# Regrouping of on-chip pools between the query/key projection phase and the sample-attention phase

A Trainium2 kernel in Tile, reviewed for correctness before it was run.

## The reference

~~~python
import math
import jax, jax.numpy as jnp
from jax import lax
import numpy as np
D_MODEL = 2048
BATCH = 1
SEQ = 1024
DEPTH = 1
DEC_BATCH = 8
DEC_SEQ = 16
PAST_LEN = 1024
CHUNK = 64
Q_BLOCK = 128
D_MIX = D_MODEL
D_POOL = D_MIX // 2
POOL_WINDOWS = (2, 4, 8, 16)
N_POOL_GROUPS = len(POOL_WINDOWS)
POOL_GROUP = D_POOL // N_POOL_GROUPS
POOL_HIST = max(POOL_WINDOWS) - 1
N_HEADS = 8
D_NOPE = 128
D_ROPE = 64
D_V = 128
D_MLA = N_HEADS * D_V
Q_RANK = D_MODEL // 4
KV_RANK = D_MODEL // 8
D_PLE = 256
ROPE_THETA = 10000.0
EPS = 1e-6
ATTN_SCALE = (D_NOPE + D_ROPE) ** -0.5
NEG_INF = -1e30
D_IN = 2 * D_POOL + Q_RANK + KV_RANK + D_ROPE + D_MLA
SPLIT_IDX = (D_POOL, 2 * D_POOL, 2 * D_POOL + Q_RANK, 2 * D_POOL + Q_RANK + KV_RANK,
             2 * D_POOL + Q_RANK + KV_RANK + D_ROPE)
kernel_name = 'hymba_pool_mla_streaming_step'
def rms_norm(x, g):
    xf = x.astype(jnp.float32)
    y = xf * lax.rsqrt(jnp.mean(xf * xf, axis=-1, keepdims=True) + EPS)
    return (y * g.astype(jnp.float32)).astype(x.dtype)
def rope_angles(pos):
    inv = ROPE_THETA ** (-(jnp.arange(0, D_ROPE, 2, dtype=jnp.float32) / D_ROPE))
    ang = pos.astype(jnp.float32)[:, None] * inv[None, :]
    return jnp.cos(ang), jnp.sin(ang)
def apply_rope(x, cos, sin):
    xf = x.astype(jnp.float32)
    x1, x2 = xf[..., :D_ROPE // 2], xf[..., D_ROPE // 2:]
    return jnp.concatenate([x1 * cos - x2 * sin, x2 * cos + x1 * sin], axis=-1).astype(x.dtype)
def multiscale_pool(u_hist, u, pos0, w_pool, pool_scale):
    B, T, C = u.shape
    ucat = jnp.concatenate([u_hist, u], axis=1).astype(jnp.float32)
    cs = jnp.concatenate([jnp.zeros((B, 1, C), jnp.float32), jnp.cumsum(ucat, axis=1)], axis=1)
    end = cs[:, POOL_HIST + 1:]
    pos = pos0 + jnp.arange(T)
    means = []
    for gi, w in enumerate(POOL_WINDOWS):
        sl = slice(gi * POOL_GROUP, (gi + 1) * POOL_GROUP)
        start = cs[:, POOL_HIST + 1 - w:POOL_HIST + 1 - w + T, sl]
        cnt = jnp.minimum(pos + 1, w).astype(jnp.float32)[None, :, None]
        means.append((end[..., sl] - start) / cnt)
    d = (jnp.concatenate(means, axis=-1) - u.astype(jnp.float32)).astype(u.dtype)
    d = d.reshape(B, T, N_POOL_GROUPS, POOL_GROUP)
    out = jnp.einsum('btgc,gcd->btgd', d, w_pool).reshape(B, T, C)
    return out * pool_scale
def chunk_causal_attention(q_nope, q_rope, k_nope, k_rope, v, q_pos, k_pos):
    B, T, H, _ = q_nope.shape
    blk = Q_BLOCK if T % Q_BLOCK == 0 else T
    nb = T // blk
    k_chunk = k_pos // CHUNK
    def to_blocks(a):
        return jnp.moveaxis(a.reshape((B, nb, blk) + a.shape[2:]), 1, 0)
    def one_block(args):
        qn, qr, qp = args
        s = (jnp.einsum('bqhd,bkhd->bhqk', qn, k_nope).astype(jnp.float32)
             + jnp.einsum('bqhr,bkr->bhqk', qr, k_rope).astype(jnp.float32)) * ATTN_SCALE
        mask = k_chunk[None, :] <= (qp // CHUNK)[:, None]
        s = jnp.where(mask[None, None], s, NEG_INF)
        pr = jax.nn.softmax(s, axis=-1).astype(v.dtype)
        return jnp.einsum('bhqk,bkhd->bqhd', pr, v)
    out = lax.map(one_block, (to_blocks(q_nope), to_blocks(q_rope), q_pos.reshape(nb, blk)))
    return jnp.moveaxis(out, 0, 1).reshape(B, T, H, D_V)
def hybrid_layer(x, p, pool_hist, ckv_hist, krope_hist, norm_g, w_in, q_norm_g, w_uq, kv_norm_g,
                 w_ukv, q_nope_g, q_rope_g, k_nope_g, k_rope_g, w_pool, pool_scale, w_out,
                 ple_norm_g, w_ple_gate, b_ple_gate, w_ple):
    B, T, _ = x.shape
    pos0 = ckv_hist.shape[1]
    xn = rms_norm(x, norm_g)
    u, g_pool, c_q, c_kv, k_r, g_mla = jnp.split(xn @ w_in, SPLIT_IDX, axis=-1)
    pool_out = multiscale_pool(pool_hist, u, pos0, w_pool, pool_scale) * jax.nn.silu(g_pool)
    new_pool = jnp.concatenate([pool_hist, u], axis=1)[:, -POOL_HIST:]
    q_pos = pos0 + jnp.arange(T)
    cos, sin = rope_angles(q_pos)
    q = (rms_norm(c_q, q_norm_g) @ w_uq).reshape(B, T, N_HEADS, D_NOPE + D_ROPE)
    q_nope = rms_norm(q[..., :D_NOPE], q_nope_g)
    q_rope = apply_rope(rms_norm(q[..., D_NOPE:], q_rope_g), cos[:, None], sin[:, None])
    ckv_new = rms_norm(c_kv, kv_norm_g)
    krope_new = apply_rope(rms_norm(k_r, k_rope_g), cos, sin)
    ckv_all = jnp.concatenate([ckv_hist, ckv_new], axis=1)
    krope_all = jnp.concatenate([krope_hist, krope_new], axis=1)
    S = ckv_all.shape[1]
    kv = (ckv_all @ w_ukv).reshape(B, S, N_HEADS, D_NOPE + D_V)
    k_nope = rms_norm(kv[..., :D_NOPE], k_nope_g)
    v = kv[..., D_NOPE:]
    attn = chunk_causal_attention(q_nope, q_rope, k_nope, krope_all, v, q_pos, jnp.arange(S))
    mla_out = attn.reshape(B, T, D_MLA) * jax.nn.silu(g_mla)
    h = x + jnp.concatenate([pool_out, mla_out], axis=-1) @ w_out
    gate = jax.nn.sigmoid(rms_norm(h, ple_norm_g) @ w_ple_gate + b_ple_gate)
    y = h + gate * (p @ w_ple)
    return y, ckv_new, krope_new, new_pool
def setup_inputs(seed: int = 0) -> dict:
    key = jax.random.key(seed)
    ks = jax.random.split(key, 32)
    f32 = jnp.float32
    def nrm(k, shape, scale=1.0):
        return jax.random.normal(k, shape, f32) * scale
    def gain(k, n):
        return 1.0 + 0.1 * jax.random.normal(k, (DEPTH, n), f32)
    return {
        'x_prompt': nrm(ks[0], (BATCH, SEQ, D_MODEL)),
        'x_sample': nrm(ks[1], (DEC_BATCH, DEC_SEQ, D_MODEL)),
        'cache_ckv': nrm(ks[2], (DEPTH, DEC_BATCH, PAST_LEN, KV_RANK)),
        'cache_krope': nrm(ks[3], (DEPTH, DEC_BATCH, PAST_LEN, D_ROPE)),
        'state_pool': nrm(ks[4], (DEPTH, DEC_BATCH, POOL_HIST, D_POOL)),
        'p_prompt': nrm(ks[5], (DEPTH, BATCH, SEQ, D_PLE)),
        'p_sample': nrm(ks[6], (DEPTH, DEC_BATCH, DEC_SEQ, D_PLE)),
        'norm_g': gain(ks[7], D_MODEL),
        'w_in': nrm(ks[8], (DEPTH, D_MODEL, D_IN), D_MODEL ** -0.5),
        'q_norm_g': gain(ks[9], Q_RANK),
        'w_uq': nrm(ks[10], (DEPTH, Q_RANK, N_HEADS * (D_NOPE + D_ROPE)), Q_RANK ** -0.5),
        'kv_norm_g': gain(ks[11], KV_RANK),
        'w_ukv': nrm(ks[12], (DEPTH, KV_RANK, N_HEADS * (D_NOPE + D_V)), KV_RANK ** -0.5),
        'q_nope_g': gain(ks[13], D_NOPE),
        'q_rope_g': gain(ks[14], D_ROPE),
        'k_nope_g': gain(ks[15], D_NOPE),
        'k_rope_g': gain(ks[16], D_ROPE),
        'w_pool': nrm(ks[17], (DEPTH, N_POOL_GROUPS, POOL_GROUP, POOL_GROUP), POOL_GROUP ** -0.5),
        'pool_scale': gain(ks[18], D_POOL),
        'w_out': nrm(ks[19], (DEPTH, D_MIX, D_MODEL), D_MIX ** -0.5),
        'ple_norm_g': gain(ks[20], D_MODEL),
        'w_ple_gate': nrm(ks[21], (DEPTH, D_MODEL, D_MODEL), D_MODEL ** -0.5),
        'b_ple_gate': nrm(ks[22], (DEPTH, D_MODEL), 0.01),
        'w_ple': nrm(ks[23], (DEPTH, D_PLE, D_MODEL), D_PLE ** -0.5),
    }
def reference(x_prompt, x_sample, cache_ckv, cache_krope, state_pool, p_prompt, p_sample,
              norm_g, w_in, q_norm_g, w_uq, kv_norm_g, w_ukv, q_nope_g, q_rope_g, k_nope_g,
              k_rope_g, w_pool, pool_scale, w_out, ple_norm_g, w_ple_gate, b_ple_gate, w_ple):
    yp, ys = x_prompt, x_sample
    B, dt = x_prompt.shape[0], x_prompt.dtype
    ckv_p, kr_p, pool_p, ckv_s, kr_s, pool_s = [], [], [], [], [], []
    for i in range(DEPTH):
        w = (norm_g[i], w_in[i], q_norm_g[i], w_uq[i], kv_norm_g[i], w_ukv[i], q_nope_g[i],
             q_rope_g[i], k_nope_g[i], k_rope_g[i], w_pool[i], pool_scale[i], w_out[i],
             ple_norm_g[i], w_ple_gate[i], b_ple_gate[i], w_ple[i])
        yp, c1, k1, s1 = hybrid_layer(
            yp, p_prompt[i], jnp.zeros((B, POOL_HIST, D_POOL), dt),
            jnp.zeros((B, 0, KV_RANK), dt), jnp.zeros((B, 0, D_ROPE), dt), *w)
        ys, c2, k2, s2 = hybrid_layer(ys, p_sample[i], state_pool[i], cache_ckv[i], cache_krope[i], *w)
        ckv_p.append(c1); kr_p.append(k1); pool_p.append(s1)
        ckv_s.append(c2); kr_s.append(k2); pool_s.append(s2)
    return (yp, ys, jnp.stack(ckv_p), jnp.stack(kr_p), jnp.stack(pool_p),
            jnp.stack(ckv_s), jnp.stack(kr_s), jnp.stack(pool_s))
_drawn_inputs = setup_inputs
def setup_inputs(seed=0):
    import zlib
    import numpy as np
    out = dict(_drawn_inputs(seed))
    spreads = {}
    factors = {'cache_ckv': 3.057,
     'cache_krope': 5.722,
     'q_norm_g': 8.0,
     'q_nope_g': 8.0,
     'q_rope_g': 8.0,
     'k_nope_g': 8.0,
     'ple_norm_g': 3.262,
     'b_ple_gate': 53.412}
    for name, (base, spread) in spreads.items():
        noise = np.random.default_rng([zlib.crc32(name.encode()), seed]).standard_normal(out[name].shape)
        drawn = base * np.exp(spread * noise) if base else spread * noise
        out[name] = __import__('jax').numpy.asarray(drawn.astype(out[name].dtype))
    for name, factor in factors.items():
        out[name] = (out[name] * factor).astype(out[name].dtype)
    return out
~~~

## The kernel before

This version passed the check below.

Parts that the change does not touch are left out, as marked.

~~~python
from contextlib import ExitStack
import concourse.bass as bass
from concourse import mybir
F32 = mybir.dt.float32
F32R = mybir.dt.float32r
I32 = mybir.dt.int32
AF = mybir.ActivationFunctionType
ALU = mybir.AluOpType
AX = mybir.AxisListType
PSUM = bass.MemoryType.PSUM
DRAM = bass.MemoryType.DRAM
D = 2048
SEQ = 1024
NB = 8
NS = 16
NTOK = SEQ + NB * NS
P = 128
KT = D // P
TB = 384
NT = NTOK // TB
HIST = 15
H = 8
DN = 128
DR = 64
QR = 512
KVR = 256
EPS = 1e-6
SCALE = (DN + DR) ** -0.5
NEG = -1e30
RSQRT_SEED = 1597463007.0
WKC = 4
GAINS = (("norm_g", KT), ("ple_norm_g", KT), ("q_norm_g", 4), ("kv_norm_g", 2), ("b_ple_gate", KT), ("pool_scale", 8),
         ("q_nope_g", 1), ("k_nope_g", 1))
class K:
# ... lines 35 to 46 left out
    def t(self, pool, shape, tag, dt=F32, **kw):
        return pool.tile(shape, dt, tag=tag, name=self.name(tag), **kw)
    def split(self, hi, lo, src, scale=None, eng=None):
        nc = self.nc
        eng = eng or nc.vector
        if scale is None:
            nc.scalar.activation(hi, src, AF.Copy)
            eng.tensor_tensor(lo, src, hi, ALU.subtract)
# ... lines 55 to 71 left out
    def spread(self, pool, ps, out, r):
# ... lines 73 to 78 left out
        nc.scalar.activation(out[:], ps[:, :n * P], AF.Copy)
def load_w(k, wp, src, chunks=range(KT // WKC), scales=None, bufs=5):
    nc = k.nc
    out = {}
    for c in chunks:
# ... lines 84 to 86 left out
        lo = k.t(wp, [P, WKC, P], "wl", F32R, bufs=bufs)
        if scales is None:
            k.split(hi[:], lo[:], raw[:])
        else:
# ... lines 91 to 100 left out
def phase1(k, sc):
    tc, nc, io = k.tc, k.nc, k.io
    es, left = ExitStack(), ExitStack()
    ap = [left.enter_context(tc.tile_pool(name="p1a", bufs=1, reuse_waits="tile")),
          es.enter_context(tc.tile_pool(name="p1b", bufs=1, side="right", reuse_waits="tile"))]
    wp = es.enter_context(tc.tile_pool(name="p1w", bufs=1, side="right", reuse_waits="tile"))
    rp = es.enter_context(tc.tile_pool(name="p1r", bufs=1, side="right", reuse_waits="tile"))
    mp = es.enter_context(tc.tile_pool(name="p1m", bufs=1, space=PSUM, reuse_waits="tile"))
    xh, xl = zip(*[[k.t(ap[t > 0], [P, KT, TB], f"A{t}{x}", F32R) for x in "hl"] for t in range(NT)])
    R = [k.t(rp, [P, TB], f"R{t}") for t in range(NT)]
# ... lines 111 to 116 left out
    def weights(kind, ct):
# ... lines 118 to 126 left out
        return out
    k.ones = k.t(k.cp, [P, P], "ones")
    nc.vector.memset(k.ones[:], 1.0)
    nc.scalar.activation(k.ones[:], k.ones[:], AF.Copy)
    w0 = {}
    with tc.tile_pool(name="p1x", bufs=1, side="right", reuse_waits="tile") as xp:
# ... lines 133 to 185 left out
    with tc.tile_pool(name="p1c", bufs=1, side="right", reuse_waits="tile") as lp:
        kc = k.t(lp, [P, 9, DR], "kc")
        ks = k.t(lp, [P, 9, DR], "ks")
        rope_tables(k, lp, kc, ks, io["k_rope_g2"], 1.0)
        acc = {}
        for i, (kind, ct) in enumerate(cts[:7]):
            w, wn = (w0 if i == 0 else wn), weights(*cts[i + 1])
            for t in range(NT):
                ps = mm_bank()
                if kind == "kr":
# ... lines 196 to 199 left out
                    k.tick()
                    k.later(rope_key(k, lp, aux_bank, ps, R[t], kc, ks, t, sc))
                    continue
                project(k, ps[:, :TB], w, xh[t], xl[t])
# ... lines 204 to 225 left out
    with tc.tile_pool(name="p1p", bufs=1, side="right", reuse_waits="tile") as pp:
        inv = k.t(pp, [P, 16], "inv")
        nc.sync.dma_start(inv[:], io["inv_cnt"])
        pool = Pool(k, pp, aux_bank, inv, sc)
        late = None
        for i, (kind, ct) in enumerate(cts[9:]):
            w, wn = wn, weights(*(cts[10 + i] if 10 + i < len(cts) else ("gm", 22)))
            for t in range(NT):
# ... lines 234 to 238 left out
                if late:
                    pool.mix(*late)
                    late = None
                if ct % 2 == 0 and t == 0:
                    pool.weights(ct // 2)
                pool.tile(ct, t, ps, R[t])
                late = (ct // 2, t) if ct % 2 else None
        w, wn = wn, weights("gm", 23)
        for t in range(NT):
# ... lines 248 to 250 left out
    gp = es.enter_context(tc.tile_pool(name="p1g", bufs=1, side="right", reuse_waits="tile"))
    for i in range(1, 8):
        w, wn = wn, weights("gm", 23 + i) if i < 7 else None
        for t in range(NT):
            gated(gp, "gm", i, t, w)
            if i == 7 and t == 0:
                left.close()
                yield
    es.close()
    yield
def rope_tables(k, pool, tcos, tsin, gain2, scale):
    nc, io = k.nc, k.io
    g = k.t(pool, [P, 2, DR], "ropeg")
# ... lines 264 to 269 left out
def rotate(k, out, xn, tmp, c, s, eng):
# ... lines 271 to 274 left out
    eng.tensor_tensor(out, xn, tmp, ALU.add)
def rope_key(k, lp, aux_bank, ps, R, kc, ks, t, sc):
    nc = k.nc
    x = k.t(lp, [P, TB], "ev", bufs=3)
# ... lines 279 to 297 left out
    sl = slice(3 * t, 3 * t + 3)
    rotate(k, o[:, :, 0, :], kr[:], tmp[:], kc[:, sl, :], ks[:, sl, :], nc.vector)
    nc.vector.tensor_copy(o[:, :, 1, :], o[:, :, 0, :])
    nc.sync.dma_start(k.io["krope"][:, sl, :], o[:, :, 0, :])
# ... lines 302 to 309 left out
class Pool:
    def __init__(self, k, pp, aux_bank, inv, sc):
        self.k, self.pp, self.aux, self.inv, self.sc = k, pp, aux_bank, inv, sc
        self.d = {}
        self.prev = None
    def weights(self, g):
        k, pp = self.k, self.pp
# ... lines 317 to 321 left out
    def window(self, u, n, out, w, lead=()):
        k, pp, nc = self.k, self.pp, self.k.nc
        L = n + HIST
# ... lines 325 to 383 left out
def consts(k):
    nc, io, cp = k.nc, k.io, k.cp
    n = io["gains"].shape[1]
    g = k.t(cp, [P, n], "gains")
    nc.sync.dma_start(g[:], io["gains"])
    o = 0
    for nm, w in GAINS:
        setattr(k, nm, g[:, o:o + w])
        o += w
    k.ident = k.t(cp, [P, P], "ident")
class Embed:
    def __init__(self, k, es, sc, banks, bufs=2):
        self.k, self.sc, self.banks, self.bufs = k, sc, banks, bufs
        self.at = None
        self.pl = es.enter_context(k.tc.tile_pool(name="p5a", bufs=1, side="right", reuse_waits="tile"))
        self.pp = es.enter_context(k.tc.tile_pool(name="p5p", bufs=1, space=PSUM, reuse_waits="tile"))
    def block(self, t, cts=range(KT), bank=None):
        k, nc, io, pl = self.k, self.k.nc, self.k.io, self.pl
        if t != self.at:
# ... lines 403 to 418 left out
            ev = k.t(pl, [P, TB], "ev", bufs=2)
            nc.vector.tensor_copy(ev[:], ps[:, :TB])
            nc.scalar.dma_start(self.sc["ple"][t][:, ct, :], ev[:])
class Shared:
    def __init__(self, k):
        self.left = ExitStack()
        pl = self.left.enter_context(k.tc.tile_pool(name="mid", bufs=1, reuse_waits="tile"))
        self.wkh = k.t(pl, [P, 2, H * DN], "wkh", F32R)
        self.wkl = k.t(pl, [P, 2, H * DN], "wkl", F32R)
    def late(self, k, es):
        pr = es.enter_context(k.tc.tile_pool(name="midr", bufs=1, side="right", reuse_waits="tile"))
        NQ = H * NS
        self.qp = k.t(pr, [P, 2, NB, NQ], "qp")
        self.qr = k.t(pr, [P, NB, NQ], "qr")
        self.lnew = k.t(pr, [P, NB, NQ], "lnew")
        self.cnw = [k.t(pr, [P, KVR + 2], f"cnw{x}", F32R) for x in "hl"]
        for tl, v in zip(self.cnw, (1.0, 0.0)):
            k.nc.scalar.activation(tl[:, KVR:], k.ones[:, :2], AF.Copy, scale=v)
def phase2(k, sc, sh, fill):
    tc, nc, io = k.tc, k.nc, k.io
    NQ = H * NS
    es = ExitStack()
    pl = es.enter_context(tc.tile_pool(name="p2a", bufs=1, reuse_waits="tile"))
    def bank(tag):
        return k.t(pp, [P, 512], tag, bufs=5 if tag == "pb" else 2)
    def raw_w(shape, src):
        raw = k.t(pl, shape, "raw", bufs=2)
        nc.sync.dma_start(raw[:], src)
        return raw
    def latent(nm, j, n, g, sfx="", bufs=2):
        t, cols = blk(j)
        pool = pl if nm == "ckv" and not sfx else pq
        raw = k.t(pool, [P, n, P], "raw" + nm + sfx, bufs=bufs if nm == "ckv" else 1)
        s = k.t(pl, [P, P], "srow", bufs=2)
        nc.sync.dma_start(raw[:], sc[nm][t][:, :, cols])
        nc.sync.dma_start(s[:], sc["s_" + nm][t][:, cols])
        for i in range(n):
            nc.vector.scalar_tensor_tensor(raw[:, i, :], raw[:, i, :], g[:, i:i + 1], s[:], ALU.mult, ALU.mult)
        hi = k.t(pool, [P, n, P], nm + "h" + sfx, F32R, bufs=bufs)
        lo = k.t(pool, [P, n, P], nm + "l" + sfx, F32R, bufs=bufs)
        k.split(hi[:], lo[:], raw[:])
        if nm == "ckv":
            nc.sync.dma_start(io["ckvT"][t][:, :, cols], raw[:])
        return hi, lo, raw
    wk = (sh.wkh, sh.wkl)
    wv = (k.t(pl, [P, 2, H * DN], "wvh", F32R), k.t(pl, [P, 2, H * DN], "wvl", F32R))
    def load_kv(c):
        sl = slice((c % 2) * 512, (c % 2 + 1) * 512)
        w = (wk, wv)[c // 2]
        k.split(w[0][:, :, sl], w[1][:, :, sl], raw_w([P, 2, 512], io["w_kv"][:, :, c * 512:(c + 1) * 512])[:])
    load_kv(0)
    ckv = {0: latent("ckv", 0, 2, k.kv_norm_g)}
    for c in range(1, 4):
        load_kv(c)
    ckv[1] = latent("ckv", 1, 2, k.kv_norm_g)
    gqk = k.t(pl, [P, 1], "gqk")
    nc.vector.scalar_tensor_tensor(gqk[:], k.q_nope_g, float(SCALE), k.k_nope_g, ALU.mult, ALU.mult)
    def inv_norms(*xs):
        v = k.t(pw, [P, len(xs), H], f"v{len(xs)}", bufs=2)
        r = k.t(pw, [P, len(xs), H], f"r{len(xs)}", bufs=2)
        for i, x in enumerate(xs):
            dim = x.shape[2]
            sq = k.t(pw, [P, H, dim], "sq")
            if dim == DN:
                for h in range(H):
                    nc.scalar.activation(sq[:, h, :], x[:, h, :], AF.Square, accum_out=v[:, i, h:h + 1])
            else:
                nc.scalar.activation(sq[:], x, AF.Square)
                nc.vector.tensor_reduce(v[:, i, :], sq[:], AX.X, ALU.add)
            nc.vector.tensor_scalar(v[:, i, :], v[:, i, :], 1.0 / dim, EPS, ALU.mult, ALU.add)
        k.rsqrt(pw, r[:], v[:], "rs")
        return [r[:, i, :].unsqueeze(2).to_broadcast([P, H, x.shape[2]]) for i, x in enumerate(xs)]
    def halves(x, r):
        for c in range(2):
            hs = slice(4 * c, 4 * c + 4)
            nc.vector.tensor_tensor(x[:, hs, :], x[:, hs, :], r[:, hs, :], ALU.mult)
    def keys(j):
        ch, cl, _ = ckv[j]
        kn = k.t(pw, [P, H, DN], "kn")
        vv = k.t(pw, [P, H, DN], "vv")
        for c in range(4):
            ps = bank("pb")
            w = (wk, wv)[c // 2]
            sl = slice((c % 2) * 512, (c % 2 + 1) * 512)
            for rt in range(2):
                k.mm3(ps[:], ch[:, rt, :], cl[:, rt, :], w[0][:, rt, sl], w[1][:, rt, sl], rt == 0, rt == 1)
            hs = slice(4 * (c % 2), 4 * (c % 2) + 4)
            src = ps[:].rearrange("p (h d) -> p h d", h=4)
            if c < 2:
                nc.scalar.activation(kn[:, hs, :], src, AF.Copy)
            else:
                nc.scalar.activation(vv[:, hs, :], src, AF.Copy)
        nc.sync.dma_start(sc["v"][:, :, j, :].rearrange("h p d -> p h d"), vv[:])
        r, = inv_norms(kn[:])
        halves(kn[:], r)
        return j, kn
    def keys_out(j, kn):
        kT = k.t(pw, [P, H, P], "T", bufs=2)
        for c in range(2):
            a = bank("pt")
            for i in range(4):
                nc.tensor.transpose(a[:, i * P:(i + 1) * P], kn[:, 4 * c + i, :], k.ident[:])
            nc.scalar.activation(kT[:, 4 * c:4 * c + 4, :], a[:].rearrange("p (h d) -> p h d", h=4), AF.Copy)
        nc.sync.dma_start(sc["kT"][:, :, j * P:(j + 1) * P].rearrange("h p q -> p h q"), kT[:])
    def queries(j):
        ch, cl, _ = cq[j]
        qn = k.t(pw, [P, H, DN + DR], "qn", bufs=2)
        for g in range(4):
            ps = bank("pb")
            for rt in range(4):
                k.mm3(ps[:, :TB], ch[:, rt, :], cl[:, rt, :], wq[g][0][:, rt, :], wq[g][1][:, rt, :], rt == 0, rt == 3)
            nc.scalar.activation(qn[:, 2 * g:2 * g + 2, :], ps[:, :TB].rearrange("p (h d) -> p h d", h=2), AF.Copy)
        r, rr = inv_norms(qn[:, :, :DN], qn[:, :, DN:])
# ... lines 532 to 534 left out
        tmp = k.t(pw, [P, H, DR], "qtmp")
        rotate(k, qr[:], qr[:], tmp[:], qc[:, j:j + 1, :].to_broadcast([P, H, DR]),
               qs[:, j:j + 1, :].to_broadcast([P, H, DR]), nc.vector)
        return j, qn, qr
    def queries_out(j, qn):
        pos = slice(j * P, (j + 1) * P)
        qT = k.t(pw, [P, H, P], "T", bufs=2)
        for c in range(2):
            a = bank("pt")
            for i in range(4):
                nc.tensor.transpose(a[:, i * P:(i + 1) * P], qn[:, 4 * c + i, :DN], k.ident[:])
            nc.scalar.activation(qT[:, 4 * c:4 * c + 4, :], a[:].rearrange("p (h d) -> p h d", h=4), AF.Copy, scale=gqk[:])
        if j < 8:
            nc.sync.dma_start(sc["qT"][:, :, pos].rearrange("h p q -> p h q"), qT[:])
# ... lines 549 to 566 left out
            for i in range(4):
                k.mm3(ps[:, i, :], w[0][:, i, rs], w[1][:, i, rs], q[0][:, i, :], q[1][:, i, :], True, True)
            for i in range(4):
                hs = slice((4 * g + i) * NS, (4 * g + i + 1) * NS)
                nc.vector.tensor_copy(sh.qp[:, rt, :, hs], ps[:, i, :].rearrange("p (b s) -> p b s", b=NB))
    def own_keys(c8):
        ch, cl, craw = c8
        mask = k.t(pw, [P, NB], "mask")
        nc.sync.dma_start(mask[:], io["own"])
        a = bank("pt")
        for rt in range(2):
            nc.tensor.transpose(a[:, rt * P:(rt + 1) * P], craw[:, rt, :], k.ident[:])
        k.split(sh.cnw[0][:, :KVR], sh.cnw[1][:, :KVR], a[:, :KVR])
        kraw = raw_w([P, P], sc["krT2"][NT - 1][:, TB - P:])
        kst = k.t(pw, [P, P], "kst", F32R)
        nc.scalar.activation(kst[:], kraw[:], AF.Copy)
        nc.vector.tensor_tensor(kst[DR:, :], kraw[DR:, :], kst[DR:, :], ALU.subtract)
        v = k.t(pw, [P, H], "v1", bufs=2)
        r = k.t(pw, [P, H], "r1", bufs=2)
        for c in range(2):
            ps = bank("pb")
            sl = slice(c * 512, (c + 1) * 512)
            for rt in range(2):
                k.mm3(ps[:], ch[:, rt, :], cl[:, rt, :], wk[0][:, rt, sl], wk[1][:, rt, sl], rt == 0, rt == 1)
            sq = k.t(pw, [P, 4, DN], "sq")
            nc.scalar.activation(sq[:], ps[:].rearrange("p (h d) -> p h d", h=4), AF.Square)
            nc.vector.tensor_reduce(v[:, 4 * c:4 * c + 4], sq[:], AX.X, ALU.add)
        nc.vector.tensor_scalar(v[:], v[:], 1.0 / DN, EPS, ALU.mult, ALU.add)
        k.rsqrt(pw, r[:], v[:], "rs")
        for c in range(2):
            bs = slice(4 * c, 4 * c + 4)
            q = hl("sw", [P, 2, 4, NQ], sh.qp[:, :, bs, :])
            qr = hl("sq", [P, 4 * NQ], sh.qr[:, bs, :].rearrange("p b q -> p (b q)"))
            ps, ro = bank("pb"), bank("pb")
            for rt in range(2):
                k.mm3(ps[:], ch[:, rt, :], cl[:, rt, :], *[x[:, rt, :, :].rearrange("p b q -> p (b q)") for x in q],
                      rt == 0, rt == 1)
            nc.tensor.matmul(ro[:], kst[:], qr[0][:], start=True, stop=False)
            nc.tensor.matmul(ro[:], kst[:], qr[1][:], start=False, stop=True)
            for i in range(4):
                nc.vector.tensor_tensor(sh.lnew[:, 4 * c + i, :].rearrange("p (h s) -> p h s", s=NS),
                                        ps[:, i * NQ:(i + 1) * NQ].rearrange("p (h s) -> p h s", s=NS),
                                        r[:].unsqueeze(2).to_broadcast([P, H, NS]), ALU.mult)
            lv = sh.lnew[:, bs, :].rearrange("p b q -> p (b q)")
            nc.vector.tensor_tensor(lv, lv, ro[:], ALU.add)
        nc.vector.tensor_tensor(sh.lnew[:], sh.lnew[:], mask[:].unsqueeze(2).to_broadcast([P, NB, NQ]), ALU.add)
    def rotary8():
        raw = k.t(pl, [P, H, P], "raw", bufs=2)
        for i in range(2):
            nc.sync.dma_start(raw[i * DR:(i + 1) * DR], sc["qrT"][:, :, SEQ:].rearrange("h p q -> p h q"))
        for h in range(H):
            nc.gpsimd.tensor_copy(sh.qr[:, :, h * NS:(h + 1) * NS], raw[:, h, :].rearrange("p (b s) -> p b s", b=NB))
    yield
    pp = es.enter_context(tc.tile_pool(name="p2p", bufs=1, space=PSUM, reuse_waits="tile"))
    pq = es.enter_context(tc.tile_pool(name="p2c", bufs=1, reuse_waits="tile"))
    pw = es.enter_context(tc.tile_pool(name="p2b", bufs=1, reuse_waits="tile"))
    cq = {8: latent("cq", 8, 4, k.q_norm_g)}
    wq = [(k.t(pq, [P, 4, TB], f"wqh{g}", F32R), k.t(pq, [P, 4, TB], f"wql{g}", F32R)) for g in range(4)]
    for g in range(4):
        for i in range(2):
            sl = slice(2 * i, 2 * i + 2)
            k.split(wq[g][0][:, sl, :], wq[g][1][:, sl, :], raw_w([P, 2, TB], io["w_uq"][g][:, sl, :])[:])
    ckv[8] = latent("ckv", 8, 2, k.kv_norm_g, "8", 1)
    qc = k.t(pq, [P, 9, DR], "qc")
    qs = k.t(pq, [P, 9, DR], "qs")
    rope_tables(k, pq, qc, qs, io["q_rope_g2"], SCALE)
    def key_steps(j):
        kp = keys(j)
        yield
        keys_out(*kp)
    def query_steps(j):
        _, qn, qr = queries(j)
        yield
        yield
        qT = queries_out(j, qn)
        if j == 8:
            q8.extend(hl(("sq", "q8")[g], [P, 4, P], qT[:, 4 * g:4 * g + 4, :]) for g in range(2))
        yield
        yield
        rotary_out(j, qr)
        if j == 8:
            rotary8()
    def run(gen):
        k.tick()
        k.later(gen)
    q8 = []
    k.later(key_steps(0))
    run(key_steps(1))
    run(query_steps(8))
    cq[0] = latent("cq", 0, 4, k.q_norm_g)
    run(query_steps(0))
    cq[1] = latent("cq", 1, 4, k.q_norm_g)
    run(query_steps(1))
    fill()
    for j in range(2, 8):
        ckv[j], cq[j] = latent("ckv", j, 2, k.kv_norm_g), latent("cq", j, 4, k.q_norm_g)
        run(key_steps(j))
        if j < 4:
            latent_queries(j - 2, q8[j - 2])
        if j == 4:
            own_keys(ckv[8])
        run(query_steps(j))
    yield
    while k.queue:
        k.tick()
    es.close()
    yield
def out_units(k, pl, pp, wp, sc):
    nc, io = k.nc, k.io
    mix = [(k.t(pl, [P, 8, TB], f"M{t}h", F32R), k.t(pl, [P, 8, TB], f"M{t}l", F32R)) for t in range(NT)]
    def fill(t, cs):
        for c in cs:
            raw = k.t(pl, [P, TB], "mraw", bufs=6)
            nc.sync.dma_start(raw[:], sc["mixp"][t][:, c, :])
            k.split(mix[t][0][:, c, :], mix[t][1][:, c, :], raw[:], eng=(nc.gpsimd, nc.vector)[c % 2])
    state = {"last": False}
    def units():
        w = load_w(k, wp, io["w_out"][0], range(2), bufs=4)
        for ct in range(KT):
            wn = load_w(k, wp, io["w_out"][ct + 1], range(2), bufs=4) if ct + 1 < KT else None
            for t in range(NT):
                ps = k.t(pp, [P, 1024], "s", bufs=2) if state["last"] else k.t(pp, [P, 512], "f")
# ... lines 689 to 696 left out
def attend_prompt(k, sc):
    tc, nc, io = k.tc, k.nc, k.io
    es, left = ExitStack(), ExitStack()
    pl = left.enter_context(tc.tile_pool(name="p3a", bufs=1, reuse_waits="tile"))
    HW = 512
# ... lines 702 to 778 left out
                pth, ptl = self.pts[i, kt // 4 * 4]
                qq = slice(P if kt == last else 0, 256)
                x = kt % 4
                k.mm3(o[:, qq], vh[:, x, :], vl[:, x, :], pth[:, x, qq], ptl[:, x, qq], kt == 0, kt == last)
            w = slice(i * 256, (i + 1) * 256)
            nc.vector.tensor_tensor(self.out[:, w], o[:], self.gate[:, w], ALU.mult)
            if i == 3:
                for t in range(NT):
                    n = min(TB, SEQ - t * TB)
                    nc.sync.dma_start(sc["mixm"][t][:, self.h, :n], self.out[:, t * TB:t * TB + n])
    part = load(0, 0)
    rope_keys()
    yield
    wp = es.enter_context(tc.tile_pool(name="w", bufs=1, side="right", reuse_waits="tile"))
    fs = ExitStack()
    fp = fs.enter_context(tc.tile_pool(name="p3f", bufs=1, side="right", reuse_waits="tile"))
    pp = fs.enter_context(tc.tile_pool(name="p3p", bufs=1, space=PSUM, reuse_waits="tile"))
    wl = left.enter_context(tc.tile_pool(name="p3b", bufs=1, reuse_waits="tile"))
    fill, units, state = out_units(k, fp, pp, wp, sc)
    late = None
    for h in range(H):
        hd = Head(h, part)
        for j in range(8):
            e = hd.scores(j)
            if h == 0 and j < 6:
                fill(j // 2, range(j % 2 * 4, j % 2 * 4 + 4))
            if late:
                late[0].values(late[1])
                late = None
            if j == 0:
                hd.parts.append(load(h, 1))
            if j == 4 and h + 1 < H:
                part = load(h + 1, 0)
            if j > (2 if h == 0 else 4 if h == H - 1 else 1):
                next(units, None)
            hd.turn(j, e)
            if j % 2:
                late = hd, j // 2
    late[0].values(late[1])
    left.close()
    yield wp
    state["last"] = True
    for _ in units:
        pass
    fs.close()
    yield
    es.close()
    yield
def blk(j):
    t, o = divmod(j, TB // P)
    return t, slice(o * P, (o + 1) * P)
def attend_samples(k, sc, sh, between, fill):
    tc, nc, io = k.tc, k.nc, k.io
    es = ExitStack()
    bp = es.enter_context(tc.tile_pool(name="p4w", bufs=1, side="right", reuse_waits="tile"))
    kp = tc.tile_pool(name="p4k", bufs=1, reuse_waits="tile")
    kb = kp.__enter__()
    pp = es.enter_context(tc.tile_pool(name="p4p", bufs=1, space=PSUM, reuse_waits="tile"))
    NQ = H * NS
    NK = 9
    HK = 4
    KW = 448
    wkh, wkl, qp, qr, lnew, cnw = sh.wkh, sh.wkl, sh.qp, sh.qr, sh.lnew, sh.cnw
    def heads(a):
        return a.rearrange("p (h s) -> p h s", s=NS)
    def queries(b):
        m = m3[b % 2]
        k.split(m[0][:, :, P:], m[1][:, :, P:], qp[:, :, b, :])
        qhl = k.t(kb, [P, 2 * NQ], "qhl", F32R, bufs=2)
        k.split(qhl[:, :NQ], qhl[:, NQ:], qr[:, b, :])
        return m, qhl
    def keys(b, f):
        cols = slice(f * HK * P, (f + 1) * HK * P)
        raw = k.t(kb, [P, 2, HK * P], "raw", bufs=2)
        nc.sync.dma_start(raw[:], io["cache_T"][b][:, :, cols])
        ch = k.t(kb, [P, 2, HK * P], "ch", F32R, bufs=3)
        cl = k.t(kb, [P, 2, HK * P], "cl", F32R, bufs=3)
        k.split(ch[:], cl[:], raw[:], eng=nc.gpsimd if b + f else nc.vector)
        kraw = k.t(kb, [P, HK * P], "kraw", bufs=2)
        for i in range(2):
            nc.sync.dma_start(kraw[i * DR:(i + 1) * DR, :], io["cache_krT"][b][:, cols])
        ks = k.t(kb, [P, HK * P], "ks", F32R, bufs=2)
        nc.scalar.activation(ks[:], kraw[:], AF.Copy)
        nc.vector.tensor_tensor(ks[DR:, :], kraw[DR:, :], ks[DR:, :], ALU.subtract)
        return ch, cl, ks
    def scores(b, f, l, q, ch, cl, ks):
        m, qhl = q
        v = k.t(kb, [P, HK, H], "v", bufs=2)
        ls = k.t(bp, [P, HK, 3 * NQ], "ls", bufs=2)
        for j in range(HK):
            c = slice(j * P, (j + 1) * P)
            ps = k.t(pp, [P, 3, 512], "k", bufs=2)
            for g in range(3):
                n = KW if g < 2 else P + NQ
                for rt in range(2):
                    if g < 2:
                        mh, ml = wkh[:, rt, g * KW:(g + 1) * KW], wkl[:, rt, g * KW:(g + 1) * KW]
                    else:
                        mh, ml = m[0][:, rt, :], m[1][:, rt, :]
                    k.mm3(ps[:, g, :n], ch[:, rt, c], cl[:, rt, c], mh, ml, rt == 0, rt == 1)
            sh.last = nc.tensor.matmul(ps[:, 2, 2 * P:], ks[:, c], qhl[:], start=True, stop=True)
            sq = k.t(kb, [P, H * DN], "sq", bufs=2)
            nc.scalar.activation(sq[:, :2 * KW].rearrange("p (g c) -> p g c", g=2), ps[:, :2, :KW], AF.Square)
            nc.scalar.activation(sq[:, 2 * KW:], ps[:, 2, :P], AF.Square)
            nc.vector.tensor_reduce(v[:, j, :], sq[:].rearrange("p (h d) -> p h d", h=H), AX.X, ALU.add)
            nc.scalar.activation(ls[:, j, :], ps[:, 2, P:], AF.Copy)
        r = k.t(kb, [P, HK, H], "r", bufs=2)
        nc.vector.tensor_scalar(v[:], v[:], 1.0 / DN, EPS, ALU.mult, ALU.add)
        k.rsqrt(kb, r[:], v[:], "rs")
        for j in range(HK):
            nc.vector.tensor_tensor(heads(l[:, f * HK + j, :]), heads(ls[:, j, :NQ]),
                                    r[:, j, :].unsqueeze(2).to_broadcast([P, H, NS]), ALU.mult)
        lv = l[:, f * HK:(f + 1) * HK, :]
        eng = nc.vector if b == NB - 1 and f else nc.gpsimd
        eng.tensor_tensor(lv, lv, ls[:, :, NQ:2 * NQ], ALU.add)
        eng.tensor_tensor(lv, lv, ls[:, :, 2 * NQ:], ALU.add)
    def weigh(b, l):
        ns = []
        for f in range(2):
            raw = k.t(bp, [P, HK, KVR], "raw", bufs=2)
            nc.sync.dma_start(raw[:], io["cache_n"][b][:, f * HK:(f + 1) * HK, :])
            n = cn[(2 * b + f) % 3]
            k.split(n[0][:, :, :KVR], n[1][:, :, :KVR], raw[:], eng=nc.gpsimd)
            ns.append(n)
        mx = k.t(bp, [P, NQ], "mx")
        nc.vector.tensor_reduce(mx[:], l[:].rearrange("p k q -> p q k"), AX.X, ALU.max)
        a = k.t(pp, [P, P], "aux")
        nc.tensor.transpose(a[:], mx[:], k.ident[:])
        m = k.t(bp, [P, 1], "m")
        nc.vector.tensor_reduce(m[:], a[:], AX.X, ALU.max)
        mb = k.t(bp, [P, P], "mb")
        nc.vector.tensor_copy(mb[:], m[:].to_broadcast([P, P]))
        a = k.t(pp, [P, 1, P], "aux")
        nc.tensor.transpose(a[:, 0, :], mb[:], k.ident[:])
        eh = k.t(bp, [P, NK, NQ], "eh", F32R)
        el = k.t(bp, [P, NK, NQ], "el", F32R)
        for c in range(0, NK, 3):
            lc = l[:, c:c + 3, :]
            nc.vector.tensor_tensor(lc, lc, a[:].to_broadcast([P, 3, NQ]), ALU.subtract)
            nc.scalar.activation(lc, lc, AF.Exp)
            k.split(eh[:, c:c + 3, :], el[:, c:c + 3, :], lc)
        o = k.t(pp, [P, KVR + 2], "aux")
        for j in range(NK):
            mh, ml = [x[:, j % HK, :] for x in ns[j // HK]] if j < 8 else [x[:] for x in cnw]
            k.mm3(o[:], eh[:, j, :], el[:, j, :], mh, ml, j == 0, j == NK - 1)
        rs = k.t(bp, [P, 1], "rsum")
        nc.vector.reciprocal(rs[:], o[:, KVR:KVR + 1])
        on = k.t(bp, [P, KVR], "on")
        nc.vector.tensor_scalar_mul(on[:], o[:, :KVR], rs[:])
        a = k.t(pp, [P, 2, P], "aux")
        for rt in range(2):
            nc.tensor.transpose(a[:, rt, :], on[:, rt * P:(rt + 1) * P], k.ident[:])
        for rt in range(2):
            nc.vector.tensor_copy(pv[:, rt, :, b, :], heads(a[:, rt, :]))
    first = keys(0, 0)
    pv = k.t(bp, [P, 2, H, NB, NS], "pv")
    m3 = [[k.t(kb, [P, 2, P + NQ], f"m3{x}{i}", F32R) for x in "hl"] for i in range(2)]
    for i in range(2):
        nc.vector.tensor_copy(m3[i][0][:, :, :P], wkh[:, :, 2 * KW:])
        nc.vector.tensor_copy(m3[i][1][:, :, :P], wkl[:, :, 2 * KW:])
    cn = [[k.t(bp, [P, HK, KVR + 2], f"cn{x}{i}", F32R) for x in "hl"] for i in range(3)]
    for pair in cn:
        for tl, v in zip(pair, (1.0, 0.0)):
            nc.scalar.activation(tl[:, :, KVR:], k.ones[:, :2 * HK].rearrange("p (a b) -> p a b", b=2), AF.Copy, scale=v)
    pend = None
    for b in range(NB):
        q = queries(b)
        l = k.t(bp, [P, NK, NQ], "l", bufs=2)
        for f in range(2):
            scores(b, f, l, q, *(keys(b, f) if b + f else first))
            if f == 0 and pend:
                weigh(*pend)
        between(b)
        nc.gpsimd.tensor_copy(l[:, 8, :], lnew[:, b, :])
        pend = (b, l)
    kp.__exit__(None, None, None)
    yield
    weigh(*pend)
    with tc.issue_after(sh.last.ins):
        fill(lambda: k.t(pp, [P, 3, 512], "k", bufs=2)[:, 0, :])
    gate = k.t(bp, [P, H, P], "gate")
    nc.sync.dma_start(gate[:], sc["gm"][NT - 1][:, :, TB - P:])
    for g in range(4):
        raw = k.t(bp, [P, 2, 2 * DN], "raw", bufs=2)
        nc.sync.dma_start(raw[:], io["w_kv"][:, :, 1024 + g * 256:1280 + g * 256])
        wvh = k.t(bp, [P, 2, 2 * DN], "wvh", F32R, bufs=3)
        wvl = k.t(bp, [P, 2, 2 * DN], "wvl", F32R, bufs=3)
        k.split(wvh[:], wvl[:], raw[:])
        ps = k.t(pp, [P, 3, 512], "k", bufs=2)[:, 0, :2 * P].rearrange("p (a q) -> p a q", a=2)
        for i in range(2):
            h = 2 * g + i
            hs = slice(i * DN, (i + 1) * DN)
            ph = k.t(bp, [P, 2, NB * NS], "ph", F32R, bufs=2)
            pl_ = k.t(bp, [P, 2, NB * NS], "pl", F32R, bufs=2)
            k.split(ph[:], pl_[:], pv[:, :, h, :, :].rearrange("p r b s -> p r (b s)"))
            for rt in range(2):
                k.mm3(ps[:, i, :], wvh[:, rt, hs], wvl[:, rt, hs], ph[:, rt, :], pl_[:, rt, :], rt == 0, rt == 1)
        gs = gate[:, 2 * g:2 * g + 2, :]
        nc.vector.tensor_tensor(gs, ps, gs, ALU.mult)
        nc.sync.dma_start(sc["mixm"][NT - 1][:, 2 * g:2 * g + 2, TB - P:], gs)
    es.close()
    yield
def phase5(k, sc, wp):
    tc, nc, io = k.tc, k.nc, k.io
    es = ExitStack()
    ep = es.enter_context(tc.tile_pool(name="p6e", bufs=1, reuse_waits="tile"))
    ms = ExitStack()
    mp = ms.enter_context(tc.tile_pool(name="p6m", bufs=1, reuse_waits="tile"))
    def bank():
        return k.t(pp, [P, 512], "mm", bufs=7)
    def ev():
        return k.t(ep, [P, TB], "ev", bufs=5)
    def block(pool, t, tag, n):
        return k.t(pool, [P, n, TB], f"{tag}{t}h", F32R), k.t(pool, [P, n, TB], f"{tag}{t}l", F32R)
    def fill(b, c, src):
        raw = ev()
        nc.sync.dma_start(raw[:], src)
        k.split(b[0][:, c, :], b[1][:, c, :], raw[:])
    mix = [block(mp, t, "M", KT // 2) for t in range(NT)]
    for t in range(NT):
        for c in range(KT // 2):
            fill(mix[t], c, sc["mixm"][t][:, c, :])
    yield
    pp = es.enter_context(tc.tile_pool(name="p6p", bufs=1, space=PSUM, reuse_waits="tile"))
    ap = es.enter_context(tc.tile_pool(name="p6a", bufs=1, side="right", reuse_waits="tile"))
    res = [block(ap, t, "A", KT) for t in range(NT - 1)]
    acc = [k.t(ep, [P, TB], f"R{t}") for t in range(NT)]
    half = range(KT // 2, KT)
    def w_out(ct):
        return load_w(k, wp, io["w_out"][ct], (2, 3), bufs=4)
    def w_gate(ct):
        return load_w(k, wp, io["w_ple_gate"][ct], scales=k.ple_norm_g, bufs=4)
    w = w_out(0)
    for ct in range(KT):
        wn = w_out(ct + 1) if ct + 1 < KT else None
        for t in range(NT):
            ps = bank()
# ... lines 1016 to 1029 left out
        w = wn
    ms.close()
    w = w_gate(0)
    lp = es.enter_context(tc.tile_pool(name="p6l", bufs=1, reuse_waits="tile"))
# ... lines 1034 to 1036 left out
    R = acc
# ... lines 1038 to 1046 left out
    for ct in range(KT):
        wn = w_gate(ct + 1) if ct + 1 < KT else None
        for t in range(NT):
            hi, lo = res[t]
# ... lines 1051 to 1061 left out
        w = wn
    es.close()
    yield
def scratch(dp, k):
# ... lines 1066 to 1076 left out
def layer(tc, io):
    k = K(tc, io)
    with tc.tile_pool(name="dram", bufs=1, space=DRAM) as dp, tc.tile_pool(name="const", bufs=1) as cp:
        sc = scratch(dp, k)
        k.cp = cp
        first = phase1(k, sc)
        next(first)
        shared = Shared(k)
        with ExitStack() as es:
            proj = phase2(k, sc, shared, lambda: embed.block(0, range(16)))
            next(proj)
# ... lines 1088 to 1097 left out
            next(samples)
            shared.left.close()
            prompt = attend_prompt(k, sc)
            next(prompt)
# ... lines 1102 to 1108 left out
def layouts(np, i):
# ... lines 1110 to 1142 left out
    pos = np.concatenate([np.arange(SEQ), np.tile(np.arange(1024, 1024 + NS), NB)]).astype(np.float32)
    inv = (10000.0 ** (-np.arange(0, DR, 2) / DR)).astype(np.float32)
    ang = (pos[:, None] * inv[None, :]).astype(np.float64)
    cs, sn = np.cos(ang).astype(np.float32), np.sin(ang).astype(np.float32)
    o["rope_cos"] = c(np.concatenate([cs, cs], axis=1).reshape(9, P, DR).transpose(1, 0, 2))
    o["rope_sin"] = c(np.concatenate([-sn, sn], axis=1).reshape(9, P, DR).transpose(1, 0, 2))
    o["inv_cnt"] = np.tile(np.float32(1) / np.arange(1, 17, dtype=np.float32), (P, 1))
    b = np.arange(P) // NS
    o["own"] = np.where(b[:, None] == np.arange(NB)[None, :], 0.0, NEG).astype(np.float32)
    return o
_OUTS = {"yT": (KT, P, NT, TB), "ckvT": (NT, P, 2, TB), "krope": (P, 9, DR), "npool": (8, P, 9, HIST)}
# ... lines 1154 to 1163 left out
def kernel(**inputs):
# ... lines 1165 to 1170 left out
    io = {n: nc.dram_tensor(n, a.shape, F32, kind="ExternalInput").ap() for n, a in arrays.items()}
    for n, s in _OUTS.items():
        io[n] = nc.dram_tensor(n, s, F32, kind="ExternalOutput").ap()
# ... lines 1174 to 1178 left out
~~~

## The change

The sample-attention phase reuses the left-side SBUF that the projection phase gives up. The change groups tiles by how long they live, so that the first cache loads and their hi/lo splits overlay memory that falls free early. The fused query/key gain moves to the constant pool, and the query rotary tables get a pool of their own behind the query weights. The cache tiles of the sample phase sit in a first pool, with the remaining working tiles in a second pool above it. Arithmetic and shapes stay the same.

~~~diff
--- before.py
+++ after.py
@@ -470,9 +470,9 @@
     ckv = {0: latent("ckv", 0, 2, k.kv_norm_g)}
     for c in range(1, 4):
         load_kv(c)
     ckv[1] = latent("ckv", 1, 2, k.kv_norm_g)
-    gqk = k.t(pl, [P, 1], "gqk")
+    gqk = k.t(k.cp, [P, 1], "gqk")
     nc.vector.scalar_tensor_tensor(gqk[:], k.q_nope_g, float(SCALE), k.k_nope_g, ALU.mult, ALU.mult)
     def inv_norms(*xs):
         v = k.t(pw, [P, len(xs), H], f"v{len(xs)}", bufs=2)
         r = k.t(pw, [P, len(xs), H], f"r{len(xs)}", bufs=2)
@@ -618,19 +618,20 @@
             nc.gpsimd.tensor_copy(sh.qr[:, :, h * NS:(h + 1) * NS], raw[:, h, :].rearrange("p (b s) -> p b s", b=NB))
     yield
     pp = es.enter_context(tc.tile_pool(name="p2p", bufs=1, space=PSUM, reuse_waits="tile"))
     pq = es.enter_context(tc.tile_pool(name="p2c", bufs=1, reuse_waits="tile"))
+    pr = es.enter_context(tc.tile_pool(name="p2d", bufs=1, reuse_waits="tile"))
     pw = es.enter_context(tc.tile_pool(name="p2b", bufs=1, reuse_waits="tile"))
     cq = {8: latent("cq", 8, 4, k.q_norm_g)}
     wq = [(k.t(pq, [P, 4, TB], f"wqh{g}", F32R), k.t(pq, [P, 4, TB], f"wql{g}", F32R)) for g in range(4)]
     for g in range(4):
         for i in range(2):
             sl = slice(2 * i, 2 * i + 2)
             k.split(wq[g][0][:, sl, :], wq[g][1][:, sl, :], raw_w([P, 2, TB], io["w_uq"][g][:, sl, :])[:])
     ckv[8] = latent("ckv", 8, 2, k.kv_norm_g, "8", 1)
-    qc = k.t(pq, [P, 9, DR], "qc")
-    qs = k.t(pq, [P, 9, DR], "qs")
-    rope_tables(k, pq, qc, qs, io["q_rope_g2"], SCALE)
+    qc = k.t(pr, [P, 9, DR], "qc")
+    qs = k.t(pr, [P, 9, DR], "qs")
+    rope_tables(k, pr, qc, qs, io["q_rope_g2"], SCALE)
     def key_steps(j):
         kp = keys(j)
         yield
         keys_out(*kp)
@@ -830,10 +831,11 @@
 def attend_samples(k, sc, sh, between, fill):
     tc, nc, io = k.tc, k.nc, k.io
     es = ExitStack()
     bp = es.enter_context(tc.tile_pool(name="p4w", bufs=1, side="right", reuse_waits="tile"))
-    kp = tc.tile_pool(name="p4k", bufs=1, reuse_waits="tile")
-    kb = kp.__enter__()
+    kp = ExitStack()
+    kc = kp.enter_context(tc.tile_pool(name="p4c", bufs=1, reuse_waits="tile"))
+    kb = kp.enter_context(tc.tile_pool(name="p4k", bufs=1, reuse_waits="tile"))
     pp = es.enter_context(tc.tile_pool(name="p4p", bufs=1, space=PSUM, reuse_waits="tile"))
     NQ = H * NS
     NK = 9
     HK = 4
@@ -848,17 +850,17 @@
         k.split(qhl[:, :NQ], qhl[:, NQ:], qr[:, b, :])
         return m, qhl
     def keys(b, f):
         cols = slice(f * HK * P, (f + 1) * HK * P)
-        raw = k.t(kb, [P, 2, HK * P], "raw", bufs=2)
+        raw = k.t(kc, [P, 2, HK * P], "raw", bufs=2)
         nc.sync.dma_start(raw[:], io["cache_T"][b][:, :, cols])
-        ch = k.t(kb, [P, 2, HK * P], "ch", F32R, bufs=3)
-        cl = k.t(kb, [P, 2, HK * P], "cl", F32R, bufs=3)
+        ch = k.t(kc, [P, 2, HK * P], "ch", F32R, bufs=3)
+        cl = k.t(kc, [P, 2, HK * P], "cl", F32R, bufs=3)
         k.split(ch[:], cl[:], raw[:], eng=nc.gpsimd if b + f else nc.vector)
-        kraw = k.t(kb, [P, HK * P], "kraw", bufs=2)
+        kraw = k.t(kc, [P, HK * P], "kraw", bufs=2)
         for i in range(2):
             nc.sync.dma_start(kraw[i * DR:(i + 1) * DR, :], io["cache_krT"][b][:, cols])
-        ks = k.t(kb, [P, HK * P], "ks", F32R, bufs=2)
+        ks = k.t(kc, [P, HK * P], "ks", F32R, bufs=2)
         nc.scalar.activation(ks[:], kraw[:], AF.Copy)
         nc.vector.tensor_tensor(ks[DR:, :], kraw[DR:, :], ks[DR:, :], ALU.subtract)
         return ch, cl, ks
     def scores(b, f, l, q, ch, cl, ks):
@@ -950,9 +952,9 @@
                 weigh(*pend)
         between(b)
         nc.gpsimd.tensor_copy(l[:, 8, :], lnew[:, b, :])
         pend = (b, l)
-    kp.__exit__(None, None, None)
+    kp.close()
     yield
     weigh(*pend)
     with tc.issue_after(sh.last.ins):
         fill(lambda: k.t(pp, [P, 3, 512], "k", bufs=2)[:, 0, :])
~~~

## The check

The check is the build for the chip, then a run in the instruction-level simulator with its race detector on. The run must end, and the outputs must be finite and agree with the reference within bounds. The ways it can end:

A. it passes
B. a data race: two accesses to the same memory (SBUF, PSUM or DRAM) that nothing orders, a PSUM bank conflict among them
C. a semaphore race: a wait that different increments can meet, or an increment or clear that is not ordered with a wait and can change what the wait sees
D. deadlock or hang: instructions wait on each other for ever, whether the build finds the cycle, the simulator stops, or the run times out
E. NaN or inf turns up in an output or on the way
F. wrong values: finite, but they differ from the reference by more than the check allows
G. a read of memory that was never written or still holds another tile's data, or an access out of bounds
H. the build refuses the kernel: no space, an operand or instruction that the hardware rules do not allow, or a check of the builder such as low-precision accumulation
I. the chip stops the program with an error

## The review, before the run

The diff changes only which pool each tile comes from. No operand, shape, engine, loop bound or DMA address is altered, so the risks are pool lifetime, stack order, slot counts, reuse waits and space.

**Lifetime of `gqk`.** It is written once by `nc.vector.scalar_tensor_tensor(gqk[:], ...)` and read as `scale=gqk[:]` in `queries_out`. `k.cp` is opened in `layer` and outlives every phase. A late tile in that pool already works: `k.ones = k.t(k.cp, ...)` is made after the `p1a` pool is open on the same side. The tag `gqk` is unique, so with one buffer it never waits for a release.

**Lifetime of `qc`, `qs` and the `ropeg` tile.** They are read by `rotate` inside `queries(j)`. Pool `p2d` sits in the same `es` as `p2c` and `p2b`, and `es.close()` comes after `while k.queue: k.tick()`. The tables therefore outlive their last reader. `ropeg` follows the pool passed to `rope_tables`.

**Stack order.** The left side opens `p2a`, `p2c`, `p2d`, `p2b`, and `ExitStack` closes them in reverse. In the sample phase `p4c` opens before `p4k`, and `kp.close()` closes `p4k` first. `p4p` is PSUM and `p4w` is on the right, so closing `kp` ahead of `es` is the same pattern as before. `shared.left.close()` still follows on the left.

**Use after close.** After `kp.close()` the code runs `weigh`, `fill` and the output loop. `weigh` allocates from `bp` and `pp` only; its `raw` tag is in `bp`. No `kb` or `kc` tile is touched.

**Names and tags.** `pr` in `phase2` is new and separate from the local in `Shared.late`. `kc` in `attend_samples` shadows nothing. `raw`, `ch`, `cl`, `kraw` and `ks` all moved together with unchanged `bufs` (2, 3, 3, 2, 2). `m3`, `qhl`, `v`, `r`, `sq` and the rsqrt scratch stay in `kb`.

**Reuse of memory in flight.** `p4c` holds 8192 + 12288 + 12288 + 4096 + 4096 = 40960 bytes per partition. `p2a` is about 31744 bytes, so `p4c` also covers the start of `p2c`. The first `cache_T` DMA can land while late queries run, and Tile must make it wait for the overlapped tiles. One new pool spanning several old ones already occurred: `p4k` lay over `p2a` and `p2c`. The waits come from tracked accesses; no hand-made semaphore is involved.

**Deadlock over slots.** Early key tiles may fill the two `raw` slots and three `ch` slots, then wait for `scores`. `scores` needs `m3` and `qhl`, whose memory waits on phase 2 tiles. Phase 2 work needs nothing from `p4c`, so the dependency runs one way. PSUM tags are unchanged: `p4p` uses 2×3 banks plus one, and `p5p` is separate.

**Space.** This place deserves the least trust. The Trainium skill's SBUF page leaves about 208 KiB (212992 bytes) per partition after the descriptor scratch. Phase 2 is neutral, because `gqk` leaves `p2a` and the rotary tables only change pools. Phases 1, 3, 4 and 5 each gain one padded 32-byte slot in `const`, which goes from 1280 to 1312 bytes.

Phase 5's visible tiles with its `M` blocks come to 73728 + 12288 + 98304, plus weights of 16384 and a raw buffer. With three raw slots that comes to about 207 KB, leaving well over 32 bytes. Phase 4's visible tiles come to about 190 KB before the embedding pool. Phases 1 and 3 are partly hidden, so a fit with less than 32 bytes to spare cannot be ruled out, but it would be a coincidence.

**Numerics and uninitialised reads.** The values are identical. `cn[..., KVR:]` and both `m3` halves are still filled before use. Both halves of `kraw` are written by its two DMAs before `ks` reads them.

**PE order.** `tc.issue_after(sh.last.ins)` still names the last score matmul.

Chances: A 90%, B 2%, C 1%, D 2%, E 0.5%, F 0.5%, G 1%, H 2.5%, I 0.5%.

Forecast: A

## The result

The version passed the check. It also gave the right result on a Trainium2 chip.

## Which parts matter

Each of these was run through the same check:

- the change without its part at lines 852 to 860 (from `raw = k.t(kb, [P, 2, HK * P], "raw", bufs=2)`) of the kernel before: passed the check

## Why

The diff moves tiles between pools and changes nothing they compute, so the points to check are that each tile outlives its last reader, the pools still nest, reused bytes are ordered, slot waits do not form a cycle, and the space suffices. The check passed, and the chip gave the right result.

**`gqk` outlives its readers.** It is written once, by `nc.vector.scalar_tensor_tensor(gqk[:], ...)`, before the first `yield` of `phase2`. It is read in `queries_out` as `scale=gqk[:]`. `layer` opens the const pool around all phases, and Tile tracks the write against each read. `k.ones = k.t(k.cp, ...)` already made a late tile in that pool. A second tile under the tag `gqk` would have shared its only slot; the printed code has none.

**The rotary tables outlive theirs.** `qc` and `qs` are read by `rotate` in `queries`. `p2d` is entered in the same `es` as `p2c` and `p2b`, and `es.close()` follows `while k.queue: k.tick()`.

**The left side still nests.** `kp` is now an `ExitStack` that enters `p4c`, then `p4k`, and `kp.close()` leaves them in reverse before the `yield`. `layer` calls `shared.left.close()` only after a `next(samples)`, so `mid`, opened earlier on the left, should go after both. Entering `p4c` in the function's `es` instead would have kept it open until the end of `attend_samples`, past the closing of `mid` if the printed `next(samples)` is the first one (not run).

**Nothing uses the closed pools.** After `kp.close()`, `weigh` takes its tiles from `bp` and `pp`, as do `fill`'s bank and the output loop. The rsqrt scratch in `kb` belongs to `scores`, whose last call comes before the close. A `weigh` tile left in `kb` would have been a slip of this kind.

**Reused bytes are ordered by tracked accesses.** `p4c` holds 40960 bytes per partition. The printed tiles now in `p2a` come to 31744, so if both start at one address and no hidden line adds to `p2a`, `p4c` also runs 9216 bytes into the next pool. The tiles of `p4c`, taken together, must then wait for accesses to more than one old pool. No explicit semaphore is in the printed code; Tile derives these waits, and the race detector found nothing unordered.

**Slot waits point backward.** Slots belong to a tag, and every moved tag kept its `bufs`. `keys(0, 0)` comes first, as `first`. Its `ch` is read by `scores(0, 0)`, which stands before `keys(0, 1)`, `keys(1, 0)` and `keys(1, 1)`. The fourth `ch` write, in `keys(1, 1)`, therefore waits for a reader earlier in code. The third `ks` write, in `keys(1, 0)`, likewise waits for the matmul in `scores(0, 0)`. Waits on old phase 2 bytes also point to earlier code. Two `ch` slots would still point backward, with less overlap (not run).

**Space suffices.** Moving `gqk` adds one padded 32-byte slot to the const pool for the whole kernel. The build accepted it.

**The run with a part left out.** With the tiles of `keys` left in `kb`, the kernel also passed. Both placements of the cache tiles therefore pass the check, and that move is not what makes the version pass. The rest of the change also stands without it.

**What the evidence does not settle.** The address of each tile, the exact meaning of `reuse_waits="tile"`, and the lines of `layer` that create and advance some of the phases are not shown. No timing is given, so whether the regrouping lets the first loads start earlier stays open.

## On a chip

This version also gave the right result on a Trainium2 chip, so for that run nothing is left open about the values. A simulator pass alone would leave open whether a load into reused SBUF meets a late reader under the chip's own timing. That rests on the waits that Tile derives. Where the old reader is itself a DMA, such as the store of `raw` to `ckvT`, the Trainium skill's DMA page adds that only the full completion count shows that all its data has landed.

## The review in hindsight

The forecast was right. The deciding step was to follow each moved tile to its last reader and each pool to its close: "After `kp.close()` the code runs `weigh`, `fill` and the output loop", with no tile from `kb` or `kc`. "Phase 2 work needs nothing from `p4c`, so the dependency runs one way" answered the deadlock question between the two phases.

Two steps were thinner than they read. "`p4k` lay over `p2a` and `p2c`" takes for granted that the pools start at the same address, which no printed line shows. The slot argument did not place waiter and holder in code order, although the `bufs` counts and the order of the `keys` and `scores` calls in the printed code allow it. The space estimate said openly where it was incomplete.

## What to carry to other kernels

When a change only moves tiles between pools, follow each tile to its last reader and compare that with the pool's close, including code that runs after a `yield`. Check that pools on one side still close in reverse order of opening, and that every tag keeps its `bufs`. A tile moved into a pool that lives for the whole kernel costs its padded slot in every phase, so add it to the fullest one. If the version also passes with one part left out, that part is not needed to pass that check.
